# A change to a kernel

A Trainium2 kernel in Tile. Each change is traced through the code before it is run; then its result is given, and at the end why.

## The inputs

From the reference program:

~~~python
D_MODEL = 1024
BATCH = 1
SEQ = 1024
DEPTH = 2
DEC_BATCH = 1
DEC_SEQ = 32
PAST_LEN = 256
CHUNK = 64
N_MIXERS = 2
N_RET_LAYERS = (DEPTH + 1) // 2
N_GLA_LAYERS = DEPTH // 2
RET_HEADS = 4
RET_DK = D_MODEL // RET_HEADS
RET_DV = 2 * D_MODEL // RET_HEADS
RET_QK = RET_HEADS * RET_DK
RET_V = RET_HEADS * RET_DV
ROPE_BASE = 10000.0
GLA_HEADS = 4
GLA_DK = D_MODEL // 2 // GLA_HEADS
GLA_DV = D_MODEL // GLA_HEADS
GLA_QK = GLA_HEADS * GLA_DK
GLA_V = GLA_HEADS * GLA_DV
GLA_GATE_RANK = 16
GLA_TAU = 16.0
D_FF = 2816
CONV_W = 3
EPS = 1e-6
kernel_name = "hybrid_retention_gla_convffn_step"
_drawn_inputs = setup_inputs
def setup_inputs(seed: int = 0) -> dict:
    key = jax.random.key(seed)
    ks = jax.random.split(key, 24)
    nrm = lambda k, shape, s: jax.random.normal(k, shape, dtype=jnp.float32) * s
    D = D_MODEL
    return {
        "x_prompt": nrm(ks[0], (BATCH, SEQ, D), 1.0),
        "x_sample": nrm(ks[1], (DEC_BATCH, DEC_SEQ, D), 1.0),
        "state_ret": nrm(ks[2], (N_RET_LAYERS, DEC_BATCH, RET_HEADS, RET_DK, RET_DV), 0.5),
        "state_gla": nrm(ks[3], (N_GLA_LAYERS, DEC_BATCH, GLA_HEADS, GLA_DK, GLA_DV), 0.5),
        "cache_conv": nrm(ks[4], (DEPTH, DEC_BATCH, CONV_W - 1, 2 * D_FF), 1.0),
        "norm_mix": 1.0 + nrm(ks[5], (DEPTH, D), 0.02),
        "norm_ffn": 1.0 + nrm(ks[6], (DEPTH, D), 0.02),
        "norm_final": 1.0 + nrm(ks[7], (D,), 0.02),
        "ret_w_in": nrm(ks[8], (N_RET_LAYERS, D, 2 * RET_QK + 2 * RET_V), D ** -0.5),
        "ret_gn_g": 1.0 + nrm(ks[9], (N_RET_LAYERS, RET_HEADS, RET_DV), 0.02),
        "ret_w_out": nrm(ks[10], (N_RET_LAYERS, RET_V, D), RET_V ** -0.5),
        "gla_w_in": nrm(ks[11], (N_GLA_LAYERS, D, 2 * GLA_QK + 2 * GLA_V + GLA_GATE_RANK), D ** -0.5),
        "gla_w_a2": nrm(ks[12], (N_GLA_LAYERS, GLA_GATE_RANK, GLA_QK), GLA_GATE_RANK ** -0.5),
        "gla_b_a": nrm(ks[13], (N_GLA_LAYERS, GLA_QK), 0.01),
        "gla_norm_g": 1.0 + nrm(ks[14], (N_GLA_LAYERS, GLA_HEADS, GLA_DV), 0.02),
        "gla_w_out": nrm(ks[15], (N_GLA_LAYERS, GLA_V, D), GLA_V ** -0.5),
        "ffn_w_up": nrm(ks[16], (DEPTH, D, 2 * D_FF), D ** -0.5),
        "ffn_conv_w": nrm(ks[17], (DEPTH, CONV_W, 2 * D_FF), CONV_W ** -0.5),
        "ffn_conv_b": nrm(ks[18], (DEPTH, 2 * D_FF), 0.01),
        "ffn_w_down": nrm(ks[19], (DEPTH, D_FF, D), D_FF ** -0.5),
    }
def setup_inputs(seed=0):
    import zlib
    import numpy as np
    out = dict(_drawn_inputs(seed))
    spreads = {}
    factors = {'norm_final': 2.859,
     'ret_gn_g': 3.52,
     'gla_b_a': 8.0,
     'gla_norm_g': 6.459,
     'ffn_conv_b': 5.482}
    for name, (base, spread) in spreads.items():
        noise = np.random.default_rng([zlib.crc32(name.encode()), seed]).standard_normal(out[name].shape)
        drawn = base * np.exp(spread * noise) if base else spread * noise
        out[name] = __import__('jax').numpy.asarray(drawn.astype(out[name].dtype))
    for name, factor in factors.items():
        out[name] = (out[name] * factor).astype(out[name].dtype)
    return out
~~~

## The kernel

This version passes the check below. Parts that the changes do not touch are left out, as marked.

~~~python
from contextlib import ExitStack
import numpy as np
import concourse.bass as bass
import concourse.tile as tile
from concourse import mybir
from concourse._compat import with_exitstack
F32 = mybir.dt.float32
F32R = mybir.dt.float32r
U32 = mybir.dt.uint32
AF = mybir.ActivationFunctionType
ALU = mybir.AluOpType
PSUM = bass.MemoryType.PSUM
P = 128
# ... lines 14 to 16 left out
TS = 32
T = TP + TS
# ... lines 19 to 30 left out
TAU = 16.0
# ... lines 32 to 34 left out
def minors(c):
# ... lines 36 to 38 left out
    while o < n:
        ln = min(128, n - o)
        out.append((o, c0 + o, ln))
# ... lines 42 to 44 left out
def trunk_kernel(ctx: ExitStack, tc: tile.TileContext, io):
    nc = tc.nc
    V, S, G, PE = nc.vector, nc.scalar, nc.gpsimd, nc.tensor
    def pool(name, bufs=1, **kw):
# ... lines 49 to 53 left out
    def const(name, shape, dt=F32, pl=None):
        t = (pl or cp).tile(shape, dt, tag=name, name=name)
# ... lines 56 to 70 left out
    def uid():
        cnt[0] += 1
        return cnt[0]
# ... lines 74 to 77 left out
    def load_w(src, dst=None, parts=1, between=None):
# ... lines 79 to 81 left out
        for j in range(parts):
            k = slice(j * D // parts, (j + 1) * D // parts)
# ... lines 84 to 94 left out
    def weights(*key):
        return ahead.pop(key) if key in ahead else load_w(io[key[0]][key[1:]])
    def proj(ps, w, c0, n):
        hi, lo = w
        for kt in range(KT):
            k = slice(kt * P, kt * P + P)
# ... lines 101 to 107 left out
    def sumsq(ss, kt, src, n, after=None):
# ... lines 109 to 114 left out
        if kt < len(ss):
            square(s_[:, :n])
            if n < 384:
                G.memset(s_[:, n:], 1.0)
        else:
            sq = nps[0].tile([P, 384], F32, tag="sq", name=f"sq{uid()}", bufs=sqb[0])
            square(sq[:, :n])
            eng = V if kt % 2 == 0 else G
            eng.tensor_tensor(s_[:, :n], s_[:, :n], sq[:, :n], op=ALU.add)
    def split_x(idx, src, kt, c0, n):
        g = gcol[:, idx, kt:kt + 1]
        ins = S.activation(xh[:, kt, c0:c0 + n], src, AF.Copy, scale=g)
# ... lines 127 to 131 left out
    def rms_a(ss, c, ps, again=False, after=None):
        i = uid()
        if again and c == 2:
            for s_ in ss:
                G.tensor_copy(s_[:, 288:384].rearrange("p (j t) -> p j t", j=3),
                              s_[:, 256:288].unsqueeze(1).to_broadcast([P, 3, TS]))
# ... lines 138 to 149 left out
        V.tensor_tensor(t_, r_, r_, op=ALU.mult)
        V.scalar_tensor_tensor(t_, t_, -0.5, m_, op0=ALU.mult, op1=ALU.mult)
        V.scalar_tensor_tensor(r_, t_, 1.5, r_, op0=ALU.add, op1=ALU.mult)
        dg = nps[0].tile([P, 3, P], F32, tag="dg", name=f"dg{i}", bufs=1)
        V.tensor_tensor(dg, ident.unsqueeze(1).to_broadcast([P, 3, P]),
                        r_.unsqueeze(2).to_broadcast([P, 3, P]), op=ALU.mult)
# ... lines 156 to 162 left out
    def rms_row(ss, c0, n, ps, after=None, join=False):
        i = uid()
        if join:
            G.tensor_tensor(ss[0][:, :n], ss[0][:, :n], ss[1][:, :n], op=ALU.add)
# ... lines 167 to 176 left out
        if logs[0]:
            for ins in (S.activation(t_, m_, AF.Ln), S.activation(r_, t_, AF.Exp, scale=-0.5)):
# ... lines 179 to 182 left out
        V.tensor_tensor(t_, r_, r_, op=ALU.mult)
        V.scalar_tensor_tensor(t_, t_, -0.5, m_, op0=ALU.mult, op1=ALU.mult)
        V.scalar_tensor_tensor(r_, t_, 1.5, r_, op0=ALU.add, op1=ALU.mult)
    def new_ss(depth=1):
        return [nps[0].tile([P, 384], F32, tag="ss", name=f"ss{uid()}", bufs=2 * depth) for _ in range(2)]
    def sample_x(pl):
        xs = pl.tile([P, KT, P], F32R, tag="xs", name=f"xs{uid()}")
        for j in range(4):
            S.copy(xs[:, :, j * TS:j * TS + TS], (xh if j < 3 else xl)[:, :, TP:T].bitcast(F32))
        return xs
    def value_rows(ps, w, t0, xs):
        for kt in range(KT):
# ... lines 195 to 201 left out
            if kt:
                PE.matmul(ps[:3 * TS], xs[:, kt, 0:3 * TS], lo, start=False, stop=False)
            PE.matmul(ps, xs[:, kt], hi, start=kt == 0, stop=kt == KT - 1)
            if kt == 0:
                PE.matmul(ps[:3 * TS], xs[:, kt, 0:3 * TS], lo, start=False, stop=False)
    def stack_left(dst, src, scale):
        a, b, c, d = [dst[j:j + TS] for j in range(0, P, TS)]
        S.activation(a, src, AF.Copy, scale=scale)
        V.scalar_tensor_tensor(b, src, scale, a.bitcast(F32), op0=ALU.mult, op1=ALU.subtract)
        S.activation(c, src, AF.Copy, scale=scale)
        S.activation(d, src, AF.Copy, scale=scale)
    def stack_v(dst, ps):
        l = slice(2 * TS, 3 * TS)
        return (S.activation(dst, ps, AF.Copy, scale=rc[:, 8:9]),
# ... lines 216 to 247 left out
    def pair_weights(sa, sb):
# ... lines 249 to 251 left out
        a, b = slice(0, 512), slice(512, 1024)
# ... lines 253 to 270 left out
    def seven(m, d, w, x, sm, snap, put, after=None):
# ... lines 272 to 277 left out
        for kt in range(4):
            k = slice(kt * P, kt * P + P)
# ... lines 280 to 303 left out
    def weight_sums_out(l, p, q):
# ... lines 305 to 308 left out
        a, b = slice(0, 512), slice(512, 1024)
# ... lines 310 to 320 left out
    def gate_leaves(u, c0, n, i, gn, after=None):
# ... lines 322 to 324 left out
        for j in range(2):
            S.activation(u[:, j], u[:, j], AF.Copy, scale=gn[:, 2 * i + j:2 * i + j + 1])
        nc.sync.dma_start(scr_g[2 * i:2 * i + 2, :, c0:c0 + n].rearrange("d p t -> p d t"), u)
    def wide(row, c0, n):
        return row[:, c0:c0 + n].unsqueeze(1).to_broadcast([P, 2, n])
# ... lines 330 to 335 left out
        def tile(self, shape, dt, tag, name, bufs=1):
            o, n, k, i = self.at[tag]
            assert k == bufs
            self.at[tag][3] += 1
            o += i % k * n
            v = self.home[:, o:o + int(np.prod(shape[1:]))]
            return v.rearrange("p (a b) -> p a b", a=shape[1]) if len(shape) > 2 else v
    def opening(cs, SA, RE, NB, gn):
        es = ExitStack()
        pp = es.enter_context(pool("ops", space=PSUM))
        cos, sin = cs
        left = [0]
        def rsm(name):
            return pp.tile([P, 512], F32, tag="sm", name=name, bufs=2)
        def banks():
            return pp.tile([P, 2, 512], F32, tag="pj", name=f"pj{uid()}", bufs=3)
# ... lines 352 to 358 left out
        with pool("x0", bufs=3, side="right") as xp:
            for c, (c0, n) in enumerate(CM):
# ... lines 361 to 363 left out
                if c == 0:
                    part(0, 2)
                    w01.append(load_w(io["w_rg"][0], parts=2, between=lambda: part(2, 2)))
                    part(4, 2)
                    part(6, 2)
                    w01.append(load_w(io["w_rg"][1]))
# ... lines 370 to 372 left out
                xs.append(xc)
# ... lines 374 to 380 left out
            def splits(c):
# ... lines 382 to 384 left out
                while copies:
                    order(copies.pop(), ins)
# ... lines 387 to 392 left out
            def norm_last(c, after):
# ... lines 394 to 397 left out
                leaves.append(lambda: gate_leaves(u, c0, n, 0, gn, last_r[0]))
# ... lines 399 to 404 left out
            for c, (c0, n) in enumerate(CM):
                ps = banks()
# ... lines 407 to 411 left out
                copies.append(S.copy(q, ps[:, :, :n]))
                qs0.append(q)
# ... lines 414 to 420 left out
            ps = banks()
# ... lines 422 to 427 left out
        def rest(steps):
            for c in (1, 2):
                c0, n = CM[c]
                ps = banks()
# ... lines 432 to 437 left out
    def pairs_phase(cs, SA, sp, UR, NB, gn, xp, finish, then):
# ... lines 439 to 441 left out
        lo, hi = slice(0, 4), slice(4, 8)
# ... lines 443 to 447 left out
        X = []
        for s in range(2):
            a, b = [slice(t, t + TH) for t in (CQ[2 * s][0], CQ[2 * s + 1][0])]
            X.append({1: x4[:, :, lo, a], 2: x4[:, :, hi, a], 3: x4[:, :, hi, b]})
        X[0].update(zip((6, 5, 7, 4), rooms_of(XS, 4)))
        X[1][6] = x4[:, :, lo, CQ[1][0]:CQ[1][0] + TH]
        X[1][5] = x4[:, :, lo, CQ[3][0]:CQ[3][0] + TH]
        steps = []
        def operands(s):
# ... lines 457 to 462 left out
            def scale(kt):
                return lambda: S.activation(st[:, kt], st[:, kt], AF.Copy, scale=gcol[:, 0, kt:kt + 1])
            def split(o, v):
                def run():
                    S.copy(X[s][o][:, 0], v)
                    V.tensor_tensor(X[s][o][:, 1], v, X[s][o][:, 0].bitcast(F32), op=ALU.subtract)
# ... lines 469 to 471 left out
            steps.extend([scale(kt) for kt in range(KT)])
# ... lines 473 to 478 left out
        X[1].update(zip((7, 4), rooms_of(sp.tile([P, 2 * sz], F32R, tag="SA", name="SA1"), 2)))
# ... lines 480 to 482 left out
        pp = es.enter_context(pool("pgs", space=PSUM))
        up = es.enter_context(pool("pgu"))
        def sm(name):
            return pp.tile([P, 512], F32, tag="ps", name=f"{name}{uid()}", bufs=8)
# ... lines 487 to 501 left out
        def leave(f, s):
            kind, *key = todo[f]
            c0, n = CQ[2 * s][0], 2 * TH
            u = U.pop((f, s))
# ... lines 506 to 516 left out
        for n, (s, f, i) in enumerate(seven_order(len(todo))):
# ... lines 518 to 528 left out
            seven(m, unit[f, s], W[f], X[s], sm, snap, put)
# ... lines 530 to 542 left out
    def retention(d1):
# ... lines 544 to 550 left out
        def v_weights():
            wv0.append(load_w(io["w_rv"][0, len(wv0)]))
        def first_loads():
            home = NB()
            early.append(home[:, 0:RH * P].rearrange("p (h t) -> p h t", h=RH))
            early.append(home[:, RH * P:RH * P + 16].rearrange("p (h t) -> p h t", h=RH))
# ... lines 557 to 559 left out
            for c in range(2):
                c0, n = CM[c]
                for j in (1, 0):
                    q = home[:, o:o + 768].rearrange("p (d t) -> p d t", d=2)
                    nc.sync.dma_start(q[:, :, :n], scr_qk[0, j, :, :, c0:c0 + n].rearrange("d p t -> p d t"))
                    early.append(q)
                    o += 768
            early.append(home)
        with pool("cs") as cp_:
            cs = [cp_.tile([P, T], F32, tag=n, name=n) for n in ("cos", "sin")]
            SA = cp_.tile([P, KT, 2 * TH], F32, tag="SA", name="SA0")
# ... lines 571 to 577 left out
        pp = es.enter_context(pool("rps", space=PSUM))
        rp = es.enter_context(pool("rp"))
        rmask, rcol = early[:2]
        for tag, shape in (("v", [P, RDV]), ("out", [P, RDV]), ("pu", [P, 2, RDV])):
            pp.tile(shape, F32, tag=tag, name=f"first_{tag}")
        last_v = [None]
        def rsm(name):
            return pp.tile([P, 512], F32, tag="sm", name=name, bufs=4)
# ... lines 586 to 605 left out
        def chunk(H, m):
# ... lines 607 to 609 left out
            L = P if m < 8 else TS
# ... lines 611 to 620 left out
            pss = pp.tile([P, 512], F32, tag="sm", name=f"pss{i}", bufs=4)
# ... lines 622 to 629 left out
            else:
                pl = rp.tile([P, P], F32R, tag="pl", name=f"pl{i}", bufs=2)
                S.copy(ph, pm)
                V.tensor_tensor(pl, pm, ph.bitcast(F32), op=ALU.subtract)
            pk = pp.tile([P, 2, P], F32, tag="sm", name=f"pk{i}", bufs=4)
# ... lines 635 to 640 left out
            else:
                kl = rp.tile([P, 2, P], F32R, tag="kl", name=f"kl{i}", bufs=2)
                S.activation(kh, pk, AF.Copy, scale=kd)
# ... lines 644 to 654 left out
            psv = pp.tile([P, RDV], F32, tag="v", name=f"psv{i}")
            def wpart(kt):
                e = slice((kt % 2) * RDV, (kt % 2) * RDV + RDV)
# ... lines 658 to 662 left out
            else:
                vl = rp.tile([P, RDV], F32R, tag="vl", name=f"vl{i}", bufs=2)
                S.activation(vh, psv, AF.Copy, scale=rc[:, m:m + 1])
# ... lines 666 to 668 left out
            if norms:
                norms.pop()(rsm)
            pu = pp.tile([P, 2, RDV], F32, tag="pu", name=f"pu{i}")
            po = pp.tile([P, RDV], F32, tag="out", name=f"po{i}")
# ... lines 673 to 681 left out
            else:
                PE.matmul(po, ph, vh, start=not cross, stop=False)
                PE.matmul(po, pl, vh, start=False, stop=False)
                PE.matmul(po, ph, vl, start=False, stop=True)
                for d in range(2):
                    PE.matmul(pu[:, d], kh[:, d], vh, start=True, stop=False)
                    PE.matmul(pu[:, d], kl[:, d], vh, start=False, stop=False)
                    PE.matmul(pu[:, d], kh[:, d], vl, start=False, stop=True)
            sn = rp.tile([P, 2, RDV], F32, tag="S", name=f"Sn{i}", bufs=2)
            if cross:
                V.scalar_tensor_tensor(sn, H.st, float(GAMMA[h] ** L), pu, op0=ALU.mult, op1=ALU.add)
            else:
                S.copy(sn, pu)
            H.st = sn
            if m >= 7:
                dst = io["o_ret_p"] if m == 7 else io["o_ret_s"]
                nc.sync.dma_start(dst[h].rearrange("(d p) e -> p d e", p=P), sn)
            bs = rp.tile([P, 6], F32, tag="bs", name=f"bs{i}", bufs=2)
            mv = rp.tile([P, 2], F32, tag="mv", name=f"mv{i}", bufs=2)
            ab = rp.tile([P, 4], F32, tag="ab", name=f"ab{i}", bufs=2)
            V.bn_stats(bs[:L], po[:L])
            V.bn_aggr(mv[:L], bs[:L])
            V.tensor_scalar(ab[:L, 0:1], mv[:L, 1:2], rcol[:L, h, 3:4], EPS,
                            op0=ALU.mult, op1=ALU.add)
            last_r[0] = S.activation(ab[:L, 1:2], ab[:L, 0:1], AF.Sqrt)
            V.reciprocal(ab[:L, 1:2], ab[:L, 1:2])
            V.tensor_tensor(ab[:L, 2:3], ab[:L, 1:2], rcol[:L, h, 2:3], op=ALU.mult)
            V.scalar_tensor_tensor(ab[:L, 3:4], mv[:L, 0:1], -1.0, ab[:L, 2:3],
                                   op0=ALU.mult, op1=ALU.mult)
            end = samp and h == RH - 1
            if end:
                on = w_tile(f"on{i}").bitcast(F32)
                ot, sg = [on[:, RDV + o:RDV + o + 4 * TS].rearrange("p (e t) -> p e t", e=4) for o in (0, 4 * TS)]
            else:
                on = rp.tile([P, RDV], F32, tag="on", name=f"on{i}", bufs=2)
                sg = rp.tile([P, 4, P], F32, tag="sg", name=f"sg{i}", bufs=3)
                ot = rp.tile([P, 4, P], F32, tag="ot", name=f"ot{i}", bufs=2)
            nc.sync.dma_start(sg[:, :, :L], scr_g[4 * h:4 * h + 4, :, t0:t0 + L].rearrange("e p t -> p e t"))
            S.activation(on[:L, :RDV], po[:L], AF.Identity, scale=ab[:L, 2:3], bias=ab[:L, 3:4])
            def norm(sm):
                pt = sm(f"pt{i}").rearrange("p (e t) -> p e t", e=4)
                for e in range(4):
                    PE.transpose(pt[:, e, :L], on[:L, e * P:e * P + P], ident[:L, :L])
                V.tensor_tensor(ot[:, :, :L], pt[:, :, :L], sg[:, :, :L], op=ALU.mult)
                nc.sync.dma_start(scr_o[0][4 * h:4 * h + 4, :, t0:t0 + L].rearrange("e p t -> p e t"),
                                  ot[:, :, :L])
            norms.append(norm)
            if m in (0, 2, 3, 5):
                j = 4 * h + (m + 1) // 2
                weight_sums_out(j // 8, j // 4 % 2, j % 4)
            yield
        units = [(h, m) for h in range(RH) for m in range(9)]
        heads = {0: Head(0)}
        first_down = []
        run = chunk(heads[0], 0)
        next(run)
        for n in range(len(units)):
            next(run)
            then = None
            if n + 1 < len(units):
                h, m = units[n + 1]
                if h not in heads:
                    heads[h] = Head(h)
                then = chunk(heads[h], m)
                next(then)
            next(run)
            if then is None:
                for split in first_down:
                    split()
            if n == len(units) - 4:
                for kt in range(3):
                    o = RH * P + 16 + kt * D
                    q = RH * P + 16 + 3 * D + kt * TH
                    first_down.append(d1.early(kt, raw_tile("he")[:, :TH] if kt == 2 else early[-1][:, q:q + TH],
                                               early[-1][:, o:o + D]))
            if n in (0, 2):
                refill(n + 1)
            if n == 4:
                xs[0] = sample_x(rp)
            run = then
        tails.append(norms.pop())
        es.close()
    def gla(closers):
        ba, smask, dmask, lmask, wa, w2s = gk
# ... lines 766 to 771 stand in the diff
        def groups_of(c):
            return [(0, 3, P)] if c < 2 else [(0, 2, P), (2, 3, TS)]
        def qk_products(h, c):
            c0, n = CM[c]
            if c == 0:
                wq[h] = weights("w_gqk", h, 0)
                wk[h] = weights("w_gqk", h, 1)
            pq = t384(pp, "pj", w=512)
            proj(pq[:, :n], wq[h], c0, n)
            pk = t384(pp, "pj", w=512)
            proj(pk[:, :n], wk[h], c0, n)
            return pq, pk
        def qk_out(c, ps):
            c0, n = CM[c]
            q = t384(g1, "q")
            V.tensor_tensor(q[:, :n], ps[0][:, :n], R[:, c0:c0 + n], op=ALU.mult)
            k = t384(g1, "k")
            V.scalar_tensor_tensor(k[:, :n], ps[1][:, :n], float(GDK ** -0.5), R[:, c0:c0 + n],
                                   op0=ALU.mult, op1=ALU.mult)
            return q, k
        def gate(h, c):
            c0, n = CM[c]
            pz = t384(pp, "pj", w=512)
            PE.matmul(pz[:, :n], w2s[:, h * P:h * P + P], asb[:, c0:c0 + n], start=True, stop=True)
            t1 = t384(g1, "t1", bufs=1)
            S.activation(t1[:, :n], pz[:, :n], AF.Abs, bias=ba[:, h:h + 1])
            t2 = t384(g1, "t2", bufs=1)
            V.tensor_scalar(t2[:, :n], pz[:, :n], ba[:, h:h + 1], 0.0, op0=ALU.add, op1=ALU.min)
            expln(t1[:, :n], t1[:, :n], AF.Exp, scale=-1.0)
            expln(t1[:, :n], t1[:, :n], AF.Ln, bias=1.0)
            V.tensor_tensor(t2[:, :n], t2[:, :n], t1[:, :n], op=ALU.subtract)
            b = t384(g1, "b")
            V.tensor_tensor_scan(b[:, :n], smask[:, :n], t2[:, :n], 0.0, op0=ALU.mult, op1=ALU.add)
            return b
        def project(h, c):
            b = gate(h, c)
            return b, *qk_out(c, qk_products(h, c))
        def weigh(h, c, bqk):
            b, q, k = bqk
            c0, n = CM[c]
            X = {}
            for s in LEVELS:
                ncol = n if s <= 16 else n // 128 * 128
                bv = b[:, :ncol].rearrange("p (m s) -> p m s", s=2 * s)
# ... lines 816 to 831 stand in the diff
            qh = t384(g2, "qh", F32R, 2)
            ql = t384(g2, "ql", F32R, 2)
            S.copy(qh[:, :n], e[:, :n])
            V.tensor_tensor(ql[:, :n], e[:, :n], qh[:, :n].bitcast(F32), op=ALU.subtract)
            eL = g2.tile([P, 3], F32, tag="eL", name=f"eL{uid()}", bufs=2)
            kd = t384(g1, "kd", bufs=1)
            for mi, (o, t0, L) in enumerate(minors(c)):
                G.tensor_tensor(kd[:, o:o + L], b[:, o:o + L],
                                b[:, o + L - 1:o + L].to_broadcast([P, L]), op=ALU.subtract)
                expln(eL[:, mi:mi + 1], b[:, o + L - 1:o + L], AF.Exp, scale=1.0 / TAU)
            expln(kd[:, :n], kd[:, :n], AF.Exp, scale=-1.0 / TAU)
            V.tensor_tensor(kd[:, :n], kd[:, :n], k[:, :n], op=ALU.mult)
            return q, k, X, qh, ql, kd, eL
        def scores(h, c, w):
# ... lines 846 to 871 stand in the diff
                        Av[:L, m0:m1, :L].rearrange("p m (b t) -> p m b t", t=2 * s)[:, :, :, s:],
# ... lines 873 to 879 stand in the diff
                                  for t in ("Ah", "Al", "kh", "kl")]
            for m0, m1, L in groups:
                if L == TS:
                    stack_left(Ahv[:, m0, :L], Av[:L, m0, :L], 1.0)
                    stack_left(khv[:, m0], pkt[:L, m0], 1.0)
                    continue
                S.copy(Ahv[:L, m0:m1, :L], Av[:L, m0:m1, :L])
                V.tensor_tensor(Alv[:L, m0:m1, :L], Av[:L, m0:m1, :L], Ahv[:L, m0:m1, :L].bitcast(F32),
                                op=ALU.subtract)
                S.copy(khv[:L, m0:m1], pkt[:L, m0:m1])
                V.tensor_tensor(klv[:L, m0:m1], pkt[:L, m0:m1], khv[:L, m0:m1].bitcast(F32),
                                op=ALU.subtract)
            return Ahv, Alv, qh, ql, khv, klv, eL
        wv = {}
        state = {}
        mask = [None]
        def mix(h, c, u):
            Ah, Al, qh, ql, kh, kl, eL = u
            c0, n = CM[c]
            mins = minors(c)
            groups = groups_of(c)
            if c == 0:
                wv[h] = [load_w(io["w_gv"][h, t]) for t in range(2)]
                if h == GH - 1:
                    preload(("w_gg", 0), ("w_gg", 1))
                state[h] = None
            if (h, c) == units[-1]:
                oraw = w_tile(f"oraw{uid()}").bitcast(F32)[:, :3 * GDV].rearrange(
                    "p (m e) -> p m e", m=3)
            else:
                oraw = g2.tile([P, 3, GDV], F32, tag="oraw", name=f"oraw{uid()}", bufs=2)
            ss = g2.tile([P, 3, 4], F32, tag="gss", name=f"gss{uid()}", bufs=2)
            vs = {}
            def split_state(st, tag):
                sh = g2.tile([P, GDV], F32R, tag=f"gSh{tag}", name=f"gSh{uid()}", bufs=1 if tag else 2)
                sl = g2.tile([P, GDV], F32R, tag=f"gSl{tag}", name=f"gSl{uid()}", bufs=1)
                S.copy(sh, st)
                V.tensor_tensor(sl, st, sh.bitcast(F32), op=ALU.subtract)
                return sh, sl
            if c == 2:
                st = g2.tile([P, GDV], F32, tag="gSi", name=f"gS{uid()}")
                nc.sync.dma_start(st, io["state_gla"][h])
                s_in = st, *split_state(st, "i")
            def value(mi):
                o, t0, L = mins[mi]
                m = t0 // P
                pv = pp.tile([P, GDV], F32, tag="v", name=f"pv{uid()}", bufs=2)
                def wpart(kt):
                    ev = slice((kt % 4) * GDV, (kt % 4) * GDV + GDV)
                    return [w_[:, ev] for w_ in wv[h][kt // 4]]
                value_rows(pv, wpart, t0, xs)
                vh = g2.tile([P, GDV], F32R, tag="vh", name=f"vh{uid()}", bufs=3)
                if t0 >= TP:
                    stack_v(vh, pv)
                    vs[mi] = vh, None
                    return
                vl = g2.tile([P, GDV], F32R, tag="vl", name=f"vl{uid()}", bufs=3)
                S.activation(vh, pv, AF.Copy, scale=rc[:, m:m + 1])
                V.scalar_tensor_tensor(vl, pv, rc[:, m:m + 1], vh.bitcast(F32),
                                       op0=ALU.mult, op1=ALU.subtract)
                vs[mi] = vh, vl
            def attend(mi):
                o, t0, L = mins[mi]
                vh, vl = vs[mi]
                samp = t0 >= TP
                st = s_in[0] if samp else state[h]
                cross = st is not None
                if cross:
                    sh, sl = s_in[1:] if samp else split_state(st, "")
                pu = pp.tile([P, GDV], F32, tag="ou", name=f"ouu{uid()}", bufs=2)
                if samp:
                    PE.matmul(pu, kh[:, mi], vh, start=True, stop=True)
                else:
                    PE.matmul(pu, kh[:, mi], vh, start=True, stop=False)
                    PE.matmul(pu, kl[:, mi], vh, start=False, stop=False)
                    PE.matmul(pu, kh[:, mi], vl, start=False, stop=True)
                sn = g2.tile([P, GDV], F32, tag="gS", name=f"gS{uid()}", bufs=2)
                if cross:
                    V.scalar_tensor_tensor(sn, st, eL[:, mi:mi + 1], pu, op0=ALU.mult, op1=ALU.add)
                else:
                    S.copy(sn, pu)
                state[h] = sn
                if t0 >= TP - P:
                    dst = io["o_gla_s"] if samp else io["o_gla_p"]
                    nc.sync.dma_start(dst[h], sn)
                po = pp.tile([P, GDV], F32, tag="ou", name=f"ou{uid()}", bufs=2)
                if samp:
                    PE.matmul(po[:L], Ah[:, mi, :L], vh, start=True, stop=False)
                else:
                    PE.matmul(po, Ah[:, mi], vh, start=True, stop=False)
                    PE.matmul(po, Al[:, mi], vh, start=False, stop=False)
                    PE.matmul(po, Ah[:, mi], vl, start=False, stop=not cross)
                if cross:
                    PE.matmul(po[:L], qh[:, o:o + L], sh, start=False, stop=False)
                    PE.matmul(po[:L], ql[:, o:o + L], sh, start=False, stop=False)
                    PE.matmul(po[:L], qh[:, o:o + L], sl, start=False, stop=True)
                S.activation(oraw[:L, mi], po[:L], AF.Square, accum_out=ss[:L, mi, 0:1])
                S.copy(oraw[:L, mi], po[:L])
            value(0)
            value(1)
            attend(0)
            value(2)
            attend(1)
            def finish():
                attend(2)
                for m0, m1, L in groups:
                    m_ = ss[:L, m0:m1, 1]
                    r_ = ss[:L, m0:m1, 2]
                    t_ = ss[:L, m0:m1, 3]
                    V.tensor_scalar(m_, ss[:L, m0:m1, 0], 1.0 / GDV, EPS, op0=ALU.mult, op1=ALU.add)
                    expln(t_, m_, AF.Ln)
                    expln(r_, t_, AF.Exp, scale=-0.5)
                    V.tensor_tensor(t_, r_, r_, op=ALU.mult)
                    V.scalar_tensor_tensor(t_, t_, -0.5, m_, op0=ALU.mult, op1=ALU.mult)
                    V.scalar_tensor_tensor(r_, t_, 1.5, r_, op0=ALU.add, op1=ALU.mult)
                    for mi in range(m0, m1):
                        V.tensor_scalar(oraw[:L, mi], oraw[:L, mi], ss[:L, mi, 2:3], None, op0=ALU.mult)
            def store(lv, room):
                for e in range(2):
                    pt = lv("pt")[:, :3 * P].rearrange("p (m i) -> p m i", m=3)
                    for mi, (o, t0, L) in enumerate(mins):
                        PE.transpose(pt[:, mi, :L], oraw[:L, mi, e * P:e * P + P], ident[:L, :L])
                    ot = room()
                    S.copy(ot[:, :n], pt.rearrange("p m i -> p (m i)")[:, :n])
# ... lines 1004 to 1012 stand in the diff
        def expln(*a, **kw):
            order(S.activation(*a, **kw), table)
        for f in closers:
            f()
        g2 = es.enter_context(pool("g2", side="right"))
        q00 = qk_out(0, p00)
        def gates_in(c):
            c0, n = CM[c]
            ps = pp.tile([P, 512], F32, tag="pj", name=f"pa{c0}", bufs=2)
            for kt in range(KT):
                PE.matmul(ps[:32, :n], wa[:, kt], xh[:, kt, c0:c0 + n], start=kt == 0, stop=False)
                PE.matmul(ps[:32, :n], wa[:, kt], xl[:, kt, c0:c0 + n], start=False, stop=kt == KT - 1)
            ar = g1.tile([32, GH * GDK], F32, tag="asr", name=f"asr{c0}")
            V.tensor_tensor(ar[:, :n], ps[:32, :n], R[:32, c0:c0 + n], op=ALU.mult)
            S.copy(asb[0:32, c0:c0 + n], ar[:, :n])
            S.copy(asb[64:96, c0:c0 + n], ar[:, :n])
            V.tensor_tensor(asb[32:64, c0:c0 + n], ar[:, :n], asb[0:32, c0:c0 + n].bitcast(F32),
                            op=ALU.subtract)
        units = [(h, c) for h in range(GH) for c in range(3)]
        gates_in(0)
        b00 = gate(*units[0])
        gates_in(1)
        gates_in(2)
        w = weigh(*units[0], (b00, *q00))
        xs = sample_x(g2)
        store = None
        for i, u in enumerate(units):
            nxt = units[i + 1] if i + 1 < len(units) else None
            if nxt:
                p = project(*nxt)
            if store:
                store[0]()
            sc = scores(*u, w)
            if store:
                store[1](lv, lambda: t384(g2, "ot"))
            h, c = u
            if c == 1 and h + 1 < GH:
                for j in range(2):
                    preload(("w_gqk", h + 1, j))
                    order(last_w[1], mask[0])
            store = mix(*u, sc)
            if nxt:
                w = weigh(*nxt, p)
        store[0]()
        tails.append(lambda sm: store[1](sm, lambda: w_tile(f"ot{uid()}").bitcast(F32)))
        es.close()
    scr_h = io["scr_h"]
    tails = []
    def run_tails(sm):
        while tails:
            tails.pop()(sm)
    def later(todo, k):
        for _ in range(min(k, len(todo))):
            todo.pop(0)()
    class Down:
        def __init__(self, nk, wsrc, hsrc, chunks, res, sm, keep, hold, narrow=0, ring=()):
            self.narrow, self.ring = narrow, list(ring)
            self.nk, self.wsrc, self.hsrc, self.chunks, self.res, self.sm = nk, wsrc, hsrc, chunks, res, sm
            self.hw = max(n for _, n in chunks)
            self.keep, self.hold, self.kept, self.ops = keep, hold, {}, {}
        def early(self, kt, hr=None, raw=None):
            c0, n = self.chunks[0]
            hr = raw_tile(f"he{uid()}")[:, :n] if hr is None else hr
            nc.sync.dma_start(hr, self.hsrc(kt)[:, c0:c0 + n])
            raw = raw_tile(f"ew{uid()}") if raw is None else raw
            nc.sync.dma_start(raw, self.wsrc(kt))
            def split():
                h, *w = [w_tile(f"{x}{uid()}") for x in ("hs", "ehi", "elo")]
                for hi, lo, src in ((h[:, :n], h[:, 512:512 + n], hr), (*w, raw)):
                    S.copy(hi, src)
                    V.tensor_tensor(lo, src, hi.bitcast(F32), op=ALU.subtract)
                if kt in self.keep:
                    self.kept[kt] = w
                self.ops[0, kt] = w, (h, h[:, 512:])
            return split
        def load(self, c, kt):
            if (c, kt) in self.ops:
                return
            c0, n = self.chunks[c]
            hr = self.room("hr")[:, :n]
# ... lines 1093 to 1103 left out
        def run(self, room, evict, norm_a, norm_b, done, nxt=()):
# ... lines 1105 to 1107 left out
            for c, (c0, n) in enumerate(self.chunks):
# ... lines 1109 to 1119 left out
                def mm(i, nt):
                    if nt not in ps:
                        ps[nt] = sm("pd")
                    k = slice(nt * P, nt * P + P)
# ... lines 1124 to 1177 left out
    def x_sums(X, x1, x2):
        lo, hi = slice(0, 4), slice(4, 8)
        b11, b21, b12, b22 = x1[:, lo], x1[:, hi], x2 and x2[:, lo], x2 and x2[:, hi]
        def split(o, v):
            def run():
                S.copy(X[o][:, 0], v)
                V.tensor_tensor(X[o][:, 1], v, X[o][:, 0].bitcast(F32), op=ALU.subtract)
# ... lines 1185 to 1193 left out
    class Pieces:
        def __init__(self, l, X, AR, sm, room, early):
            self.l, self.X, self.sm, self.room, self.early = l, X, sm, room, early
# ... lines 1197 to 1214 left out
        def pull(self, n=1):
            for _ in range(min(n, len(self.queue))):
                s, m, src = self.queue.pop(0)
# ... lines 1218 to 1220 left out
                self.ready.append((s, m, v))
        def part_one(self):
            for s in range(2):
                a, b = [slice(t, t + TH) for t in (CQ[2 * s][0], CQ[2 * s + 1][0])]
                lo, hi = scr_h[0:4], scr_h[4:8]
                sm_ = scr_s.rearrange("k p (a t) -> k p a t", a=2)
                for m, src in ((1, lo[:, :, a]), (2, hi[:, :, a]), (5, sm_[:, :, 0, b]), (6, sm_[:, :, 1, b]),
                               (7, sm_[:, :, 0, a]), (4, sm_[:, :, 1, a]), (3, hi[:, :, b])):
                    self.queue.append((s, m, src.rearrange("k p t -> p k t")))
        def splits(self):
            def run():
                s, m, v = self.ready.pop(0)
                S.copy(self.X[s][m][:, 0], v)
                V.tensor_tensor(self.X[s][m][:, 1], v, self.X[s][m][:, 0].bitcast(F32), op=ALU.subtract)
# ... lines 1235 to 1239 left out
        def operands(self, s):
            X = self.X[s]
            lo, hi = slice(0, 4), slice(4, 8)
            b11, b21, b12, b22 = [x[:, k] for x in self.stg for k in (lo, hi)]
            def split(o, v):
                def run():
                    S.copy(X[o][:, 0], v)
                    V.tensor_tensor(X[o][:, 1], v, X[o][:, 0].bitcast(F32), op=ALU.subtract)
# ... lines 1248 to 1253 left out
        def weights(self, p, q):
            a, b = slice(0, 512), slice(512, 1024)
# ... lines 1256 to 1271 left out
        def run(self):
# ... lines 1273 to 1283 left out
            def one(u, m):
# ... lines 1285 to 1293 left out
                seven(m, D_[u], self.W[p, q], self.X[s], self.sm, snap, put)
# ... lines 1295 to 1324 left out
    def ffn_up(l, X, todo, fc, sm, nxt, after):
# ... lines 1326 to 1330 left out
        def put(f, j, s, half, op, t, b):
            u = U[f][:, j]
            t0 = (2 * s + half) * TH
            parts = [(2 + t0, 0, TH)] if t0 + TH <= TP else [(2 + t0, 0, TP - t0), (TP + 4, TP - t0, TS)]
# ... lines 1335 to 1340 left out
        def product(f, s, i, after):
            m = FIRST.get((f, s), ORD)[i]
            if i == 0:
                unit[f, s] = {}
                if s == 0:
                    u = U[f] = room("u").rearrange("p (j t) -> p j t", j=2)
                    G.memset(u[:, :, 0:2], 0.0)
                    for j in range(2):
                        G.tensor_copy(u[:, j, TP + 2:TP + 4], cc[:, j * NF + f])
            return seven(m, unit[f, s], W[f], X[s], sm, snap, lambda j, *a: put(f, j, s, *a), after)
        def conv(f):
            u, c = U.pop(f), room("c").rearrange("p (j t) -> p j t", j=2)
            for j in range(2):
                nt = j * NF + f
                uj, cj = u[:, j], c[:, j]
                G.tensor_copy(cst[:, nt, 0:2], uj[:, TP:TP + 2])
                G.tensor_copy(cst[:, nt, 2:4], uj[:, T + 2:T + 4])
                S.activation(cj, uj[:, 2:T + 4], AF.Identity, scale=cw[:, nt, 2:3], bias=cw[:, nt, 3:4])
# ... lines 1359 to 1369 left out
        for n, (_, s, k) in enumerate(sorted(seq)):
# ... lines 1371 to 1384 left out
            if n == 3:
                todo.pop(0)(mm)
# ... lines 1387 to 1398 left out
    def second(l, scr, wg, wo, gncol, ntile, nxt):
# ... lines 1400 to 1404 left out
        pp = es.enter_context(pool(f"pps{l}", space=PSUM))
        def sm(name):
            return pp.tile([P, 512], F32, tag="ps", name=f"{name}{uid()}", bufs=8)
# ... lines 1408 to 1427 left out
        def ring(o, size, bufs, home=AR):
# ... lines 1429 to 1444 left out
        with pool(f"xb{l}") as xbp:
            XB = xbp.tile([P, 48 * TH], F32R, tag="XB", name=f"XB{l}")
            X = x_room(XB)
# ... lines 1448 to 1461 left out
            def done(c, xr):
                c0, n = CQ[c]
                out = []
                for kt in range(KT):
# ... lines 1466 to 1469 left out
                    out.append(run)
                if c % 2 == 0:
                    first.append(xr)
                    return out + x_sums(X[c // 2], xr, None)
                a, b = x_sums(X[c // 2], first[-1], xr)
# ... lines 1475 to 1486 left out
            pieces = Pieces(l, X, AR, sm, uroom, down.early)
            ffn_up(l, X, todo, (cw, cc, cst, uroom), sm, pieces, d1.last_mm)
            pieces.run()
        def second_room(dp):
            kw = []
            rest = rooms(xr=ring(0, KT * 384, 2), hr=ring(6344, 384, 3), sq=ring(7496, 384, 6))
            def room(name):
                if name == "kw":
                    kw.append(1)
# ... lines 1496 to 1525 left out
        tails.append(tail)
# ... lines 1527 to 1530 left out
    def final_phase(down, room, sm):
        def scale_g(a, nt):
            S.activation(a, a, AF.Copy, scale=gcol[:, 4, nt:nt + 1])
        squares = []
        def evict(c, nt, a, ps, ss):
# ... lines 1536 to 1543 left out
            if nt % 2 == 0 or nt == 7:
                squares.append(sq)
            else:
                G.tensor_tensor(squares[-1], squares[-1], sq, op=ALU.add)
        def norm(c, ss):
            rms_row(ss, *CM[c], sm("pn"), None, c < 2)
        def scale(c, xr, kt):
            c0, n = CM[c]
            a = xr[:, kt:kt + 2]
            eng = G if c == 2 and kt == 6 else V
            eng.tensor_tensor(a, a, R[:, c0:c0 + n].unsqueeze(1).to_broadcast([P, 2, n]), op=ALU.mult)
            (S if c == 2 and kt % 4 else nc.sync).dma_start(io["o_y"][:, kt:kt + 2, c0:c0 + n], a)
        def done(c, xr):
            return [lambda kt=kt: scale(c, xr, kt) for kt in range(0, KT, 2)]
# ... lines 1558 to 1561 left out
        for kt in (6, 0, 2, 4):
            scale(2, xr, kt)
# ... lines 1564 to 1567 left out
def _constants():
# ... lines 1569 to 1571 left out
    pos = np.concatenate([np.arange(TP), PAST + np.arange(TS)]).astype(f)
# ... lines 1573 to 1577 left out
    for h in range(RH):
# ... lines 1579 to 1581 left out
        rcol[:, h, 1] = np.where(i < TS, g ** np.maximum(31.0 - i, 0.0), 0.0) * RDK ** -0.5
# ... lines 1583 to 1676 left out
~~~

## The check

Each version is built for the chip and then run in the instruction-level simulator with its race detector on. The run must end, and the outputs must be finite and agree with the reference within bounds. A version can fail by a data race, a semaphore race, a deadlock, NaN or inf, wrong values, a read of memory that it has not written, or a refusal by the build. The simulator fills memory that was never written with NaN and refuses most reads of bytes that still belong to an earlier tile. Tile gives a tile its slot at its first write; tiles of one tag take their slots in the order in which the code first writes them, while other ready work may be reordered; a deadlock over slots is found when the kernel is built.

## Change 1, to the kernel above

~~~diff
--- before.py
+++ after.py
@@ -766,6 +766,12 @@
         es = ExitStack()
         g1 = es.enter_context(pool("g1"))
         pp = es.enter_context(pool("gps", space=PSUM))
+        banks = [pp.tile([P, 3, P], F32, tag=f"lv{j}", name=f"lv{j}") for j in range(2)]
+        for t in banks:
+            V.memset(t, 0.0)
+        def small():
+            banks.append(banks.pop(0))
+            return banks[-1]
         def t384(pl, tag, dt=F32, bufs=2, w=384):
             return pl.tile([P, w], dt, tag=tag, name=f"{tag}_{uid()}", bufs=bufs)
         wq, wk = {}, {}
@@ -816,16 +822,19 @@
                 nblk = ncol // (2 * s)
                 d = t384(g1, "d")
                 dv = d[:, :ncol].rearrange("p (m s) -> p m s", s=2 * s)
-                G.tensor_tensor(dv, bv, bv[:, :, s - 1:s].to_broadcast([P, nblk, 2 * s]), op=ALU.subtract)
                 x = t384(g1, f"x{s}", bufs=1)
                 xv = x[:, :ncol].rearrange("p (m s) -> p m s", s=2 * s)
-                expln(dv[:, :, :s], dv[:, :, :s], AF.Exp, scale=-1.0 / TAU)
-                expln(dv[:, :, s:], dv[:, :, s:], AF.Exp, scale=1.0 / TAU)
                 kq = k[:, :ncol].rearrange("p (m s) -> p m s", s=2 * s)
                 qq = q[:, :ncol].rearrange("p (m s) -> p m s", s=2 * s)
-                V.tensor_tensor(xv[:, :, :s], dv[:, :, :s], kq[:, :, :s], op=ALU.mult)
+                if s > 1:
+                    G.tensor_tensor(dv, bv, bv[:, :, s - 1:s].to_broadcast([P, nblk, 2 * s]), op=ALU.subtract)
+                    expln(dv[:, :, :s], dv[:, :, :s], AF.Exp, scale=-1.0 / TAU)
+                    V.tensor_tensor(xv[:, :, :s], dv[:, :, :s], kq[:, :, :s], op=ALU.mult)
+                else:
+                    G.tensor_tensor(dv[:, :, 1:], bv[:, :, 1:], bv[:, :, :1], op=ALU.subtract)
+                expln(dv[:, :, s:], dv[:, :, s:], AF.Exp, scale=1.0 / TAU)
                 V.tensor_tensor(xv[:, :, s:], dv[:, :, s:], qq[:, :, s:], op=ALU.mult)
-                X[s] = x
+                X[s] = (x if s > 1 else k), x
             e = t384(g1, "e", bufs=1)
             expln(e[:, :n], b[:, :n], AF.Exp, scale=1.0 / TAU)
             V.tensor_tensor(e[:, :n], e[:, :n], q[:, :n], op=ALU.mult)
@@ -846,26 +855,31 @@
             q, k, X, qh, ql, kd, eL = w
             mins = minors(c)
             groups = groups_of(c)
-            pa = pp.tile([P, 3, P], F32, tag="lv", name=f"pa{uid()}", bufs=2)
+            pa = small()
+            PE.matmul(pa.rearrange("p m i -> p (m i)"), zero[:, :P], zero[:, P:], start=True, stop=True)
             for mi, (o, t0, L) in enumerate(mins):
-                PE.matmul(pa[:L, mi, :L], k[:, o:o + L], q[:, o:o + L], start=True, stop=True)
+                for a in range(0, L, TS):
+                    e = slice(o + a, o + a + TS)
+                    PE.matmul(pa[a:a + TS, mi, a:a + TS], k[:, e], q[:, e], start=True, stop=True)
                 for s in (64, 32, 16):
                     for a in range(0, L, 2 * s):
                         if a + 2 * s > L:
                             continue
-                        PE.matmul(pa[a:a + s, mi, a + s:a + 2 * s], X[s][:, o + a:o + a + s],
-                                  X[s][:, o + a + s:o + a + 2 * s], start=True, stop=True)
+                        PE.matmul(pa[a:a + s, mi, a + s:a + 2 * s], X[s][0][:, o + a:o + a + s],
+                                  X[s][1][:, o + a + s:o + a + 2 * s], start=True, stop=True)
             A = t384(g1, "A", bufs=1)
             Av = A.rearrange("p (m i) -> p m i", i=P)
             for m0, m1, L in groups:
                 V.tensor_tensor(Av[:L, m0:m1, :L], pa[:L, m0:m1, :L],
                                 dmask[:L, :L].unsqueeze(1).to_broadcast([L, m1 - m0, L]), op=ALU.mult)
             for li, s in enumerate(LOW):
-                pl = pp.tile([P, 3, P], F32, tag="lv", name=f"pl{uid()}", bufs=2)
+                pl = small()
                 for mi, (o, t0, L) in enumerate(mins):
-                    PE.matmul(pl[:L, mi, :L // 2], X[s][:, o:o + L],
-                              X[s][:, o:o + L].rearrange("p (b t) -> p b t", t=2 * s)[:, :, s:],
-                              start=True, stop=True)
+                    for a in range(0, L, TS):
+                        e = slice(o + a, o + a + TS)
+                        PE.matmul(pl[a:a + TS, mi, a // 2:a // 2 + 16], X[s][0][:, e],
+                                  X[s][1][:, e].rearrange("p (b t) -> p b t", t=2 * s)[:, :, s:],
+                                  start=True, stop=True)
                 for m0, m1, L in groups:
                     M, B = m1 - m0, L // (2 * s)
                     mask[0] = V.copy_predicated(
@@ -873,7 +887,7 @@
                         lmask[:L, li, :L // 2].rearrange("p (b t) -> p b t", t=s).unsqueeze(1).to_broadcast(
                             [L, M, B, s]),
                         pl[:L, m0:m1, :L // 2].rearrange("p m (b t) -> p m b t", t=s))
-            pkt = pp.tile([P, 3, P], F32, tag="lv", name=f"pkt{uid()}", bufs=2)
+            pkt = small()
             for mi, (o, t0, L) in enumerate(mins):
                 PE.transpose(pkt[:L, mi], kd[:, o:o + L], ident)
             Ahv, Alv, khv, klv = [t384(g2, t, F32R, 2).rearrange("p (m i) -> p m i", i=P)
@@ -1004,9 +1018,11 @@
                     nc.sync.dma_start(scr_o[1][2 * h + e, :, c0:c0 + n], ot[:, :n])
             return finish, store
         asb = g1.tile([96, T], F32R, tag="asb", name="asb")
+        zero = g1.tile([32, P + 384], F32R, tag="zero", name="zero")
+        G.memset(zero.bitcast(F32), 0.0)
         p00 = qk_products(0, 0)
         def lv(name):
-            return pp.tile([P, 3, P], F32, tag="lv", name=f"{name}{uid()}", bufs=2).rearrange("p m t -> p (m t)")
+            return small().rearrange("p m t -> p (m t)")
         run_tails(lv)
         table = S.preload_act_table_set("natural_log_exp_and_others")
         order(table, last_r[0])
~~~

### Trace

1. The hunks in order.
- H1 (`gla`, top): two persistent PSUM tiles `banks`, tags `lv0`, `lv1`, shape [128,3,128] fp32, each zeroed by `V.memset`; `small()` rotates them.
- H2 (`weigh`): for `s == 1` the first half of `d` and `x` is skipped; `X[s]` becomes the pair `(x or k, x)`.
- H3 (`scores`): `pa = small()`, a zero matmul over all of `pa` from SBUF `zero`, then `k.q` as 32×32 diagonal blocks; levels 64, 32, 16 use the pair.
- H4: `pl = small()`, the low levels as 32-row blocks `pl[a:a+32, mi, a//2:a//2+16]`.
- H5: `pkt = small()`.
- H6: SBUF tile `zero` [32, 512] F32R in `g1`, written by `G.memset(zero.bitcast(F32), 0.0)`; `lv` returns `small()`.

2. PSUM space. Old tag `lv` had `bufs=2`, two banks. New `lv0` and `lv1` hold 384 × 4 = 1536 bytes each, padded to one bank each. With `pj`, `v` and `ou` at two banks each the total stays 8. SBUF grows by 512 × 4 = 2 KiB per partition in `g1`; the SBUF total cannot be formed from the printed lines.

3. Rotation. `banks = [lv0, lv1]`. The first `small()` moves lv0 to the end and returns it, the second returns lv1, and so on. Could a tile be handed out while its last content is unread? In `scores`, `pa` is read by the `dmask` multiply before the first `pl` is taken. Each `pl` is read by `copy_predicated` inside its own trip, so `pl` two trips later meets a read already traced. `pkt` is read by `S.copy(khv...)`, the subtract and `stack_left` before `store[1](lv, ...)` takes `pt` twice. Each `pt` is read by `S.copy(ot...)` in its trip. No more than one bank is awaiting a reader when the other is taken. Tile orders the write after read on the same tile. The final store is given `sm`, after `es.close()`, so it does not touch `banks`.

4. H2 at `s == 1`. The old first half computed `exp(-(b - b)/16) * k = k` on even columns. The new pair uses `k` itself as `lhsT`. On odd columns `k` differs from the old `x`, which held the q side there; those rows belong to keys in the second half, which the old mask had to reject. `dv[:, :, 1:]` is written, exponentiated and read; `xv[:, :, 1:]` is written; the matmul reads `X[1][1]...[:, :, s:]`, odd columns only. No unwritten column of `d` or `x1` is read. `k` was already read in `scores`, so its lifetime is unchanged. The GpSimd subtract has SBUF operands only.

5. H3, partitions. For L = 128, a = 0, 32, 64, 96: the output starts at each quadrant start with M = 32, which the Trainium skill, "TensorE: Matmul & The Clock Gate", allows as column tiles at 0/32/64/96. For c = 2, mi = 2, L = 32, only a = 0. Each matmul is a single `start=True, stop=True` group, so clearing bits costs no partial sum.

6. H3, coverage. The read is `pa[:L, m0:m1, :L]`. The lower off-diagonal blocks, for example rows 64..127 by columns 0..63, are no longer written by `k.q`. The zero matmul writes [128, 384] first, N = 384 ≤ 512, so they hold 0. Upper blocks come from s = 64 (rows 0..63, columns 64..127) and s = 32 (rows 0..31 by 32..63, rows 64..95 by 96..127). Inside diagonal blocks s = 16 overwrites rows a..a+15, columns a+16..a+31 after `k.q`, in program order on TensorE. Entries that `dmask` keeps lie in these blocks as before; the rest are 0 times the mask.

7. Row tiles. The zero matmul has K = 32 on partitions 0..31, and the following matmuls have K = 128 into the same bank and quadrants. The Trainium skill, "PSUM — Partial Sum Buffer", states that two TensorE writes from different row tiles of one tiling mode into one bank × quadrant collide. Here both start at row 0, so the K = 128 matmul needs array rows 0..31 that the K = 32 one occupies; they are not disjoint tiles of one mode. The suspicion closes on the shared start row.

8. H4. `LOW` and `LEVELS` are left out. For s ≤ 16, 2s divides 32. At a = 0 the columns are 0..15; at a = 64, 32..47; at a = 96, 48..63. In the old layout the second-half columns of tokens a..a+31 sat at a/2..a/2+15, so the kept entries land where they did. `copy_predicated` still reads the whole `pl[:L, m0:m1, :L//2]`, including bytes this trip does not write. Those bytes belong to the same persistent tile, written first by `V.memset(t, 0.0)` and later by finite products or transposes. The mask rejects pairs from different 32-blocks, since a level-s pair shares a block of 2s. The read is of written bytes under the same name.

9. H1 timing. The memsets are the first writes of `lv0`, `lv1` and wait only for banks of the earlier pool, closed by `es.close()` in `retention`. The pending tail `norm` runs through `run_tails(lv)` and needs those banks only after the memsets. It rearranges 384 columns as `e=4`, 96 each, with L = 32 ≤ 96, the shape the old `lv` gave. No cycle appears.

10. H6, operand type. `zero` is declared F32R and feeds both operands of the matmul in step 6 as float32r. Who writes it? Only `G.memset(zero.bitcast(F32), 0.0)`, whose output is plain fp32. Every other float32r matmul operand in the printed code is produced with an F32R output: `S.copy(qh...)`, `V.tensor_tensor(ql...)`, `S.copy(asb...)`, `S.activation(xh...)`; `bitcast(F32)` appears there on reads. One F32R tile is written through an F32 view, `w_tile(...).bitcast(F32)` as `on` and `oraw`, but it is then consumed as F32 by transposes. `zero` is the one case written as fp32 and consumed as float32r. The Trainium skill, "DMA: Bandwidth & Descriptors", treats float32 to float32r as a cast, so the types are distinct to the toolchain; whether the verifier refuses an unrounded producer the Trainium skill does not say. The value 0.0 is the same in both readings. GpSimd writing SBUF is legal, and the memset precedes the first `scores`.

11. Weighing. PSUM space, rotation and ordering close on printed lines; coverage and index mapping also rest on the level lists and masks, which are left out. The riskiest new access is the masked read of partly rewritten `pl`, closed by `V.memset(t, 0.0)` on persistent tiles. The float32r producer in step 10 is the remaining risk, a refusal at build, but no printed line or stated rule makes it a fault, and the numbers are unaffected. The unformed SBUF total is a smaller risk of the same kind. The forecast is a pass, with a build refusal as the next most likely outcome.

Verdict before the run: it passes the check (chance of passing: 62 in 100).

### Result

The version passed the check. It also gave the right result on a Trainium2 chip.

## Why change 1 passed

A near version read memory that it had not written, or went out of bounds:

~~~text
RuntimeError: Attempt to read data for psum tensor pl1168_17933 (id: 569) accessed memory that's potentially conflicting with
  - pr1115_17458 (line 1417, id: 555)
  - pr1131_17673 (line 1019, id: 560)
~~~

From that version to this one:

~~~diff
--- before.py
+++ after.py
@@ -767,4 +767,10 @@
         g1 = es.enter_context(pool("g1"))
         pp = es.enter_context(pool("gps", space=PSUM))
+        banks = [pp.tile([P, 3, P], F32, tag=f"lv{j}", name=f"lv{j}") for j in range(2)]
+        for t in banks:
+            V.memset(t, 0.0)
+        def small():
+            banks.append(banks.pop(0))
+            return banks[-1]
         def t384(pl, tag, dt=F32, bufs=2, w=384):
             return pl.tile([P, w], dt, tag=tag, name=f"{tag}_{uid()}", bufs=bufs)
@@ -850,5 +856,5 @@
             mins = minors(c)
             groups = groups_of(c)
-            pa = pp.tile([P, 3, P], F32, tag="lv", name=f"pa{uid()}", bufs=2)
+            pa = small()
             PE.matmul(pa.rearrange("p m i -> p (m i)"), zero[:, :P], zero[:, P:], start=True, stop=True)
             for mi, (o, t0, L) in enumerate(mins):
@@ -868,5 +874,5 @@
                                 dmask[:L, :L].unsqueeze(1).to_broadcast([L, m1 - m0, L]), op=ALU.mult)
             for li, s in enumerate(LOW):
-                pl = pp.tile([P, 3, P], F32, tag="lv", name=f"pl{uid()}", bufs=2)
+                pl = small()
                 for mi, (o, t0, L) in enumerate(mins):
                     for a in range(0, L, TS):
@@ -882,5 +888,5 @@
                             [L, M, B, s]),
                         pl[:L, m0:m1, :L // 2].rearrange("p m (b t) -> p m b t", t=s))
-            pkt = pp.tile([P, 3, P], F32, tag="lv", name=f"pkt{uid()}", bufs=2)
+            pkt = small()
             for mi, (o, t0, L) in enumerate(mins):
                 PE.transpose(pkt[:L, mi], kd[:, o:o + L], ident)
@@ -1017,5 +1023,5 @@
         p00 = qk_products(0, 0)
         def lv(name):
-            return pp.tile([P, 3, P], F32, tag="lv", name=f"{name}{uid()}", bufs=2).rearrange("p m t -> p (m t)")
+            return small().rearrange("p m t -> p (m t)")
         run_tails(lv)
         table = S.preload_act_table_set("natural_log_exp_and_others")
~~~

The weakest place is the masked read of `pl`. Each matmul now writes only `pl[a:a + TS, mi, a // 2:a // 2 + 16]`. At L = 128 that is four 32×16 blocks, 2048 of the 128×64 = 8192 elements per `mi` that `copy_predicated` reads through `pl[:L, m0:m1, :L // 2]`. Before the change one matmul wrote all of `pl[:L, mi, :L // 2]`, so a fresh tile was safe.

The deciding rule is the check's, and the message shows it for this read: the simulator refuses most reads of bytes that still belong to an earlier tile. In the near version `pl = pp.tile(..., tag="lv", ..., bufs=2)` is a new tile each trip. The read of `pl1168_17933` met bytes of `pr1131_17673`, handed out by `lv` (line 1019 is its `return pp.tile(...)` in the near version), and of `pr1115_17458`, from an earlier PSUM pool (line 1417 is the `return pp.tile(...)` of `sm` in `second`, ten lines below its place in the first kernel).

Here `pl = small()` returns one of two persistent tiles. `V.memset(t, 0.0)` writes every byte under that tile's name first, and `lv` draws from the same pair, so leftover bytes stay the tile's own. The mask (values not printed) evidently discards them, since simulator and chip both gave right values. The near version on a chip: not run.

The trace in hindsight. Step 8 decided it, by the cause the near version's message confirms.

Step 9 is likely false: "The pending tail `norm` runs through `run_tails(lv)`". `norm` asks for `pt{i}`, while the tile in the message that came through `lv` is `pr1131_17673`; the tail that asked for it is left out.

Step 10 is false: "One F32R tile is written through an F32 view". Three `w_tile(...).bitcast(F32)` sites are printed: `on`, `oraw` and the last store's `ot`, which a DMA reads.

Steps 4, 6 and 8 rested on unprinted `dmask` and `lmask` values. Step 9 also names the wrong earlier pool: line 1417 of the message lies in `second`, not in `retention`. Step 4's "so its lifetime is unchanged" is false but harmless: `X[1][0]` is now `k`, so its last read moves from the `pa` products to the low-level ones, still inside `scores`. The result settles the float32r `zero` (step 10), SBUF space (step 2) and, on the chip run, the K = 32 matmul (step 7).

To carry over. When a change shrinks a matmul's output to blocks while the reader still spans the whole region, count written against read elements and check that the unwritten ones were written earlier under the same tile, since the simulator refused this read from a fresh tile although it was masked.
